# A change to a kernel

A Trainium2 kernel in raw Bass. Each change is traced through the code before it is run; then its result is given, and at the end why.

## The inputs

From the reference program:

~~~python
D_MODEL = 1024
BATCH = 1
SEQ = 1024
DEPTH = 2
DEC_BATCH = 8
DEC_SEQ = 4
PAST_LEN = 4096
PAGE_SIZE = 128
N_MIXERS = 2
HEAD_DIM = 64
A_HEADS = 12
A_KV_HEADS = 4
A_GROUP = A_HEADS // A_KV_HEADS
WINDOW = 128
BLOCK = 128
W_BUF = min(WINDOW, PAST_LEN)
B_WIDTH = 768
B_GROUPS = 4
B_GROUP_DIM = B_WIDTH // B_GROUPS
CHUNK = 128
X_HEADS = 4
X_WIDTH = X_HEADS * HEAD_DIM
N_MEM = 256
D_FF = 2816
CONV_W = 3
N_A = (DEPTH + 1) // 2
N_B = DEPTH // 2
A_Q = A_HEADS * HEAD_DIM
A_KV = A_KV_HEADS * HEAD_DIM
A_IN = A_Q + 2 * A_KV + X_WIDTH
A_OUT = A_Q + X_WIDTH
B_IN = 2 * B_WIDTH + X_WIDTH
B_OUT = B_WIDTH + X_WIDTH
EPS = 1e-6
NEG = -1e30
kernel_name = 'swa_sink_gmlp_chunk_memattn_convffn_step'
~~~

The reference program's inputs, by name, type and shape:

~~~text
x_prompt: float32 [1, 1024, 1024]
x_sample: float32 [8, 4, 1024]
cache_win_k: float32 [1, 8, 128, 4, 64]
cache_win_v: float32 [1, 8, 128, 4, 64]
cache_mem_k: float32 [2, 8, 256, 4, 64]
cache_mem_v: float32 [2, 8, 256, 4, 64]
state_conv: float32 [2, 8, 2, 2816]
mem_prompt: float32 [1, 256, 1024]
norm1_g: float32 [2, 1024]
norm2_g: float32 [2, 1024]
mem_norm_g: float32 [2, 1024]
w_in_a: float32 [1, 1024, 1536]
q_norm_a: float32 [1, 64]
k_norm_a: float32 [1, 64]
sinks_a: float32 [1, 12]
w_out_a: float32 [1, 1024, 1024]
w_in_b: float32 [1, 1024, 1792]
v_norm_b: float32 [1, 768]
w_s_b: float32 [1, 4, 128, 128]
b_s_b: float32 [1, 4, 128]
w_out_b: float32 [1, 1024, 1024]
w_mem_kv: float32 [2, 1024, 512]
xq_norm: float32 [2, 64]
xk_norm: float32 [2, 64]
w_ffn_in: float32 [2, 1024, 5632]
conv_w: float32 [2, 3, 2816]
conv_b: float32 [2, 2816]
w_down: float32 [2, 2816, 1024]
~~~

## The kernel

This version passes the check below. Parts that the changes do not touch are left out, as marked.

~~~python
from contextlib import ExitStack
import concourse.bass as bass
from concourse import mybir
F32 = mybir.dt.float32
F32R = mybir.dt.float32r
ACT = mybir.ActivationFunctionType
ALU = mybir.AluOpType
AX = mybir.AxisListType.X
P = 128
D_MODEL = 1024
KD = D_MODEL // P
SEQ = 1024
# ... lines 13 to 44 left out
ALL_ROW = 20
NSEL = 11
N_SSQ = (KD - 1) * NCH
RING = 4
KEYS_S = BLOCK + TS
def unit_tiles(layer):
    return [8, 9, *range(8), 10, 11] if layer == 0 else [12, 13, *range(6, 12), *range(6)]
def stat_tiles(layer):
    return unit_tiles(layer)[0:10 if layer == 0 else 8]
NORM_ORDER = [*range(24, 30), *range(24)]
STAT_AT = {(3, 0): [0], (3, 1): [1], (3, 2): [2], (4, 1): [3], (5, 1): [4], (6, 1): [5], (7, 1): [6], (8, 1): [7],
           (11, 0): [8, 9]}
MEM_AT = {(6, 2): 2, (7, 0): 5, (7, 2): 3, (8, 0): 6}
SETS_AT = {9: [(0, 4), (1, 0), (1, 4), (2, 0), (2, 4), (3, 0)], 10: [(0, 4), (1, 0), (1, 4), (2, 0), (2, 4), (3, 0)],
           11: [(2, 4), (3, 0)]}
def set_at(u, c, k):
    at = SETS_AT.get(u, [])
    return 6 * (u - 9) + at.index((c, k)) if (c, k) in at else None
def piece(e):
    return e // KD, e % KD
FRONT = [("in", 0), ("in", 1)]
for _u in range(2, IN_A):
    FRONT.append(("in", _u))
    if _u < 6:
        FRONT += [("mem", 2 * (_u - 2)), ("mem", 2 * (_u - 2) + 1)]
X_LANDS = [0, 2, 4, 8, 16]
FRONT_RB = [6, 7, 5]
NORM_BANK = [6, 7, 5]
MEANS_AFTER = [1, 2, 9]
def mean_bank(u, c):
    return 6 + c if c < 2 else 3 * ((u + 1) % 2) + 2
FRONT_X = [(0, 0), (1, 0), (0, 1), (1, 1), (0, 2), (1, 2)]
def item_pairs(layer):
    out = [("mem", p, 2 * b) for p in range(2) for b in range(NB // 2)]
    if layer == 0:
        out += [("swa", q, 2 * b) for q in range(6) for b in range(NB // 2)]
    return out
def item(layer, n):
    kind, q, b = item_pairs(layer)[n // 2]
    return kind, q, b + n % 2
def down_bank(q, last):
    return (3 + (q + 1) % 5) if not last else [0, 1, 2, 6, 7][q] if q < 5 else 3 + q % 5
SAMPLE_AT = (5, 0)
PE_STEPS = ({0: "window scores", 1: "memory scores", 3: "window turn", 4: "new turn", 5: "memory turn",
             6: "window values", 7: "memory values", 8: "first outputs", 9: "last outputs"},
            {0: "memory scores", 3: "memory turn", 4: "memory values", 5: "last outputs"})
ACT_STEPS = ({1: "window exp", 2: "memory exp", 3: "window turn", 4: "new turn", 5: "memory turn",
              6: "window values", 7: "memory values"},
             {1: "memory exp", 3: "memory turn", 4: "memory values"})
DVE_STEPS = ({0: "window top", 1: "memory top", 2: "window sums", 3: "memory sums", 8: "first outputs",
              9: "last outputs"},
             {0: "memory top", 2: "memory sums", 5: "last outputs"})
# ... lines 97 to 102 stand in the diff
    return (8 if layer == 0 else 12) + p
def out_tile(layer, k):
    return k if k < 6 else mem_tile(layer, k - 6)
def hybrid_step(nc, d, o, slopes):
    ctx = ExitStack()
    with ctx:
        cursor = [(nc.sbuf_base + 31) // 32 * 32]
        def size(shape):
            n = 4
            for s in shape[1:]:
                n *= s
            return (n + 31) // 32 * 32
        def put(name, shape, dt=F32):
            t = nc.alloc_sbuf_tensor_at(name, shape, dt, offset=cursor[0])
            cursor[0] += size(shape)
            return t
        def sem(name):
            return ctx.enter_context(nc.semaphore(name))
        x = put("x", [P, KD, T])
        raw = put("raw", [P, 2, D_MODEL])
        w_hi = put("w_hi", [P, 2, D_MODEL], F32R)
        w_lo = put("w_lo", [P, 2, D_MODEL], F32R)
        ident = put("ident", [P, P])
        sel = put("sel", [P, NSEL, 32])
        gain = put("gain", [P, 6, KD])
        hgain = put("hgain", [P, 6])
        qgain = put("qgain", [P, 3])
        vgain = put("vgain", [P, 6])
        cols = put("cols", [P, 8])
        sink_p = put("sink_p", [P, 12])
        sink_s = put("sink_s", [P, 3])
        nsink_p = put("nsink_p", [P, 12])
        nsink_s = put("nsink_s", [P, 3])
        conv_c = put("conv_c", [P, 2, NF, 4])
        state_at = cursor[0]
        state_in = put("state_in", [P, NF, 16])
        state_out_at = cursor[0]
        state_out = put("state_out", [P, NF, 18])
        state_end = cursor[0]
        cursor[0] = state_at
        halves_a = put("halves_a", [P, P])
        ones_a = put("ones_a", [P, P])
        assert cursor[0] <= state_out_at
        cursor[0] = state_end
        mem_k = put("mem_k", [P, 4, N_MEM])
        mem_v = put("mem_v", [P, 2, 2, 256])
        h_at = cursor[0]
        h_hi = put("h_hi", [P, KD, T], F32R)
        h_lo = put("h_lo", [P, KD, T], F32R)
        r_at = cursor[0]
        cursor[0] = h_at
        s_k = put("s_k", [P, 2, DEC_BATCH, KEYS_S])
# ... lines 155 to 214 left out
        p_t = put("p_t", [P, 2, 2 * 2 * P])
# ... lines 216 to 228 left out
        p_t1 = put("p_t1", [P, 2, 2 * 2 * P])
# ... lines 230 to 259 left out
        assert stat_at >= rb_at and hole_end <= rstd_at - size([96, CH])
        rb = put("rb", [P, T])
        assert mix_at + size([P, 2, T]) <= rb_at and gate_at + size([P, 2, T]) <= rb_at
        assert end_a <= top and end_b <= top, (end_a, end_b, top)
        ps = ctx.enter_context(nc.psum_tensor("ps", [P, 8, 512], F32))
        def banks(b, n, width):
            return ps[:, b:b + n, :].rearrange("p b n -> p (b n)")[:, 0:width]
        consts = sem("consts_landed")
        consts2 = sem("sel_t_landed")
        gain_landed = sem("gain_landed")
        x_landed = [sem(f"x_landed{j}") for j in range(len(X_LANDS))]
        mem_landed = sem("mem_landed")
        state_landed = sem("state_landed")
        raw_landed = [sem(f"raw_landed{s}") for s in range(2)]
        hi_cut = sem("hi_cut")
        prepped = sem("units_prepared")
        proj = sem("chunks_projected")
        freed = [sem(f"chunks_taken{s}") for s in range(2)]
        squared = sem("squares_written")
        squared_x = sem("x_squares_written")
        added_x = sem("x_squares_added")
        first_landed, first_hi, first_lo = sem("first_half_landed"), sem("first_half_high"), sem("first_half_low")
        first_scaled = sem("first_units_scaled")
        ssq_added = sem("squares_added")
        ssq_sum = sem("square_sums")
        rooted = sem("roots_written")
        recip = sem("rstd_written")
        ones_made = sem("ones_made")
        sel_cut, z_hi = sem("sel_t_rounded"), sem("z_rstd_high_part")
        spread = sem("rstd_spread")
        rb_taken = sem("rstd_of_tokens_written")
        h_cut = sem("h_high_parts")
        h_ready = sem("h_low_parts")
        outs = sem("outputs_written")
        state_stored = sem("conv_state_written")
        neg = sem("constants_derived")
        v_stored = sem("window_v_stored")
        n_out = [0]
        mem_sqd, mem_add, mem_st, mem_root, mem_rs = (sem(f"mem_{n}") for n in
            ("squared", "squares_added", "stat", "root", "rstd"))
        mem_hc, mem_hr = (sem(f"mem_h_{n}") for n in ("high", "ready"))
        mem_rbt, mem_stored = sem("mem_rstd_of_tokens_written"), sem("mem_v_stored")
        mem_kn, mem_vt = sem("mem_k_normed"), sem("mem_v_turned")
        mem_vd = sem("mem_v_taken")
        mem_ksq = sem("mem_k_squared")
        mem_proj, mem_taken = sem("mem_projected"), sem("mem_projections_taken")
        mx = []
        gate_names = ("gate_in", "masked", "gate_turned", "gate_taken", "gate_mixed", "gate_biased", "gate_mult",
                      "gelud", "z_sq_added")
        local_names = ("z_spread", "turned", "turned_taken", "s_keys", "bias_made", "sink_put", "s_biased")
        for l in range(2):
            names = ("z_sq", "z_stat", "z_root", "z_rstd", "z_spread", "z_normed", "turned", "turned_taken",
# ... lines 312 to 318 stand in the diff
        a_pre, c0_done, conv1, conv_done, silued, c_scaled, g_cut, g_done = (
            [sem(f"{n}{l}") for l in range(2)] for n in
            ("prefix_copied", "conv_started", "conv_tap1", "conv_done", "silu_done", "silu_scaled", "g_high",
             "g_ready"))
        dn_done, dn_added = sem("down_projected"), sem("down_added")
        zeroed = sem("conv_padding_zeroed")
        st_copied = sem("conv_state_copied")
        CONST_LOADS = [("ident", ident), ("sel", sel), ("hgain", hgain), ("vgain", vgain),
                       ("cols", cols), ("sink_p", sink_p), ("sink_s", sink_s), ("conv_c", conv_c),
                       ("nd_p", nd_p), ("nd_s", nd_s)]
        NCONST = len(CONST_LOADS)
        block = ctx.enter_context(nc.Block())
        @block.sync
        def _(sp):
            def load_front(n):
                kind, q = FRONT[n]
                sp.dma_start(raw[:, n % 2], d["w"][S_INA + unit_tiles(0)[q] if kind == "in" else q]).then_inc(raw_landed[n % 2], 16)
            def load_x(j, ks, c):
                cs = slice(c * CH, (c + 1) * CH)
                sp.dma_start(x[:, ks, cs], d["x_t"][:, ks, cs]).then_inc(x_landed[j], 16)
            first = d["w"][S_INA + unit_tiles(0)[0]]
            sp.dma_start(raw[:, 0, 0:D_MODEL // 2], first[:, 0:D_MODEL // 2]).then_inc(first_landed, 16)
            load_x(0, slice(0, 2), 0)
            sp.dma_start(gain[:, :, :], d["gain"]).then_inc(gain_landed, 16)
            sp.dma_start(raw[:, 0, D_MODEL // 2:], first[:, D_MODEL // 2:]).then_inc(raw_landed[0], 16)
            load_x(1, slice(2, 4), 0)
            load_x(2, slice(4, KD), 0)
            load_front(1)
            load_x(3, slice(0, KD), 1)
            load_x(4, slice(0, KD), 2)
            for name, t in CONST_LOADS:
                sp.dma_start(t[:], d[name]).then_inc(consts, 16)
            sp.dma_start(mem_x[:, :, :], d["mem_t"]).then_inc(mem_landed, 16)
            sp.dma_start(sel_t[:, :, :], d["sel_t"]).then_inc(consts2, 16)
            for n in range(2, len(FRONT)):
                sp.wait_ge(prepped, n - 1)
                load_front(n)
            def stream(i0, i1):
                with sp.Fori(i0, i1) as i:
                    for s in range(2):
                        sp.wait_ge(prepped, 2 * i + s - 1)
                        sp.dma_start(raw[:, s:s + 1], d["w"][bass.ds(2 * i + s, 1)].rearrange("o p n -> p o n")) \
                          .then_inc(raw_landed[s], 16)
            stream(S_OUTA // 2, (S_OUTA + 2) // 2)
            m = mx[0]
            sp.wait_ge(proj, 3 * (R_INA + IN_A))
            for i in range(2):
                sp.dma_start(s_k[:, i, :, 0:BLOCK], d["s_k"][:, i]).then_inc(m["caches"], 16)
            sp.dma_start(s_mk[0][:, :, :, :], d["s_mk"][0]).then_inc(m["caches"], 16)
            sp.wait_ge(freed[0], 3 * ((R_INA + IN_A) // 2))
            sp.wait_ge(freed[1], 3 * ((R_INA + IN_A) // 2))
            sp.dma_start(o["win_v_p"], z[:, 10:12, T - BLOCK:T]).then_inc(v_stored, 16)
# ... lines 371 to 388 left out
        def _(pool):
# ... lines 390 to 443 left out
            for l in range(2):
# ... lines 445 to 455 left out
                def normalise(n):
# ... lines 457 to 462 left out
                    ins.then_inc(m["normed"], 1)
# ... lines 464 to 491 left out
                if l == 0:
# ... lines 493 to 500 left out
                    pool.wait_ge(mg["gate_in"], 16 * 4)
                    pool.affine_select(out=ws_t[:, :, :], in_=ws_t[:, :, :], compare_op=ALU.is_ge, fill=0.0, base=0,
                                       pattern=[[0, 4], [1, P]], channel_multiplier=-1).then_inc(mg["masked"], 1)
                    pool.affine_select(out=ws4[:, :, :], in_=ws4[:, :, :], compare_op=ALU.is_ge, fill=0.0, base=0,
                                       pattern=[[0, 4], [1, TS]], channel_multiplier=-1).then_inc(mg["masked"], 1)
# ... lines 506 to 510 left out
        def _(pe):
# ... lines 512 to 527 left out
            def unit(n, r, slot, w=None, early=None, after=None, cut=None, ws=None, inside=None):
                pe.wait_ge(prepped, n + 1)
                for c in range(NCH):
# ... lines 531 to 533 left out
                    if cut is not None:
                        chunk(slot, slot, c, CUT_ORDER[cut][AHEAD if c == 0 else 0:],
                              lambda k: pe.wait_ge(mx[cut]["o_done"], KD * c + CUT_ORDER[cut].index(k) + 1),
# ... lines 537 to 735 left out
            def gate(first_scores):
                m = mx[1]
                tiles = [("s", 0)] + [("p", b) for b in range(NB)]
                pe.wait_ge(m["masked"], 2)
# ... lines 740 to 761 left out
                            pe.wait_ge(freed[1], 3 * ((R_INB + IN_B) // 2))
                        if q == NB:
                            first_scores()
                        out = banks(4 - 2 * (q % 2), 2, 768)
                        ww = ws4 if kind == "s" else ws_t
                        for t in range(6):
                            for half in range(2):
                                grp = (2 * t + half) // 3
                                f0 = t * P + 64 * half
                                if (2 * t) // 3 == (2 * t + 1) // 3:
                                    if half == 0:
                                        mm = pe.matmul(out[:, t * P:t * P + w], vn_tok[0:w, q % 2, f0:f0 + P],
                                                       ww[:, grp, :], start=True, stop=True)
                                else:
                                    mm = pe.matmul(out[64 * half:64 * half + 64, t * P:t * P + w],
                                                   vn_tok[0:w, q % 2, f0:f0 + 64], ww[:, grp, :], start=True, stop=True)
                        mm.then_inc(m["gate_mixed"], 1)
            def prompt_attention(l):
                m = mx[l]
                pairs = item_pairs(l)
                se, pt = (s_exp, p_t) if l == 0 else (s_exp1, p_t1)
                M = len(pairs)
                def scores(n):
                    kind, q, b = item(l, n)
                    if n >= 2:
                        pe.wait_ge(m["ready"] if item(l, n - 2)[0] == "swa" else m["exped"], n - 1)
                    q0 = TS + b * BLOCK
                    for part in range(2):
                        for half in range(2):
                            rows, lanes = slice(64 * half, 64 * half + 64), slice(64 * part, 64 * part + 64)
                            out = ps[lanes, 2 * (n % 2) + half]
                            if kind == "swa":
                                w0, w1 = max(BLOCK if b == 0 else 0, 64 * part), 192 + 64 * part
                                keys = z[rows, 6 + q // 3, q0 - BLOCK + w0:q0 - BLOCK + w1]
                            else:
                                w0, w1 = 0, 256
                                keys = mem_k[rows, 2 * l + q, :]
                            tile = q if kind == "swa" else mem_tile(l, q)
                            mm = pe.matmul(out[:, w0:w1], z[rows, tile, q0 + 64 * part:q0 + 64 * part + 64], keys,
                                           start=True, stop=True)
                    mm.then_inc(m["scored"], 1)
                def first_outputs():
                    pe.wait_ge(prepped, (S_OUTA, S_OUTB)[l] + 1)
                    pe.wait_ge(m["exped"], 2 * M)
                    pe.wait_ge(freed[0], 3 * ((R_OUTA, R_OUTB)[l] // 2))
                    chunk(0, 0, 0, CUT_ORDER[l][0:AHEAD],
                          lambda k: pe.wait_ge(m["o_done"], CUT_ORDER[l].index(k) + 1), last=False)
                def turn(n):
                    kind, q, b = item(l, n)
                    pe.wait_ge(m["normed"], n + 1)
                    if n == 0 and l == 0:
                        pe.wait_ge(m["turned_taken"], 2)
# ... lines 814 to 820 stand in the diff
                            for part in range(2):
                                rows = slice(64 * part, 64 * part + 64)
                                mm = pe.transpose(ps[:, 4 + part, at:at + 64],
                                                  se[rows, n % RING, half, kc * P:(kc + 1) * P], ident[rows, rows])
# ... lines 825 to 831 stand in the diff
                    for kc in range(kc0, 2):
                        for half in range(2):
                            if kind == "swa":
                                g = 2 * (q // 3) + half
                                vals = v_tok[:, b - 1 + kc, g * HD:(g + 1) * HD]
                            else:
                                vals = mem_v[:, l, kc, (2 * q + half) * HD:(2 * q + half + 1) * HD]
                            at = (kc * 2 + half) * P
                            o0 = (n % 2) * P
                            mm = pe.matmul(ps[64 * half:64 * half + 64, 6, o0:o0 + P], vals, pt[:, n % 2, at:at + P],
                                           start=(kc == kc0), stop=(kc == 1))
                    if n % 2 == 1:
                        mm.then_inc(m["pv"], 1)
                def turn_values(q):
                    bank = 4 + q if q < 2 else 7
                    if q >= 2:
                        pe.wait_ge(m["turned_taken"], q + 2)
                    for b in (2 * q, 2 * q + 1):
                        for t in range(2):
                            at = ((b % 2) * 2 + t) * P
                            mm = pe.transpose(ps[:, bank, at:at + P], z[:, 10 + t, TS + b * BLOCK:TS + (b + 1) * BLOCK],
                                              ident[:, :])
                    mm.then_inc(m["turned"], 1)
                def turn_sample_rows():
                    pe.wait_ge(m["z_normed"], 30)
                    for t in range(2):
                        pe.transpose(ps[0:TS, 7, t * P:(t + 1) * P], z[:, 6 + t, 0:TS], ident[:, :])
                    for t in range(2):
                        mm = pe.transpose(ps[0:TS, 7, (2 + t) * P:(3 + t) * P], z[:, 10 + t, 0:TS], ident[:, :])
                    mm.then_inc(m["turned"], 1)
                if l == 0:
                    pe.wait_ge(mem_vd, 2)
                    pe.wait_ge(freed[0], 3 * ((R_INA + IN_A) // 2))
                    pe.wait_ge(freed[1], 3 * ((R_INA + IN_A) // 2))
                    scores(0)
                    scores(1)
                    z_set(14)
                    turn_values(0)
                    turn_values(1)
                    scores(2)
                    scores(3)
                if l == 1:
                    gate(lambda: scores(0))
                    pe.wait_ge(m["gate_biased"], NB)
                for it in range(0 if l == 1 else 2, M + 2):
                    if l == 0 and it == 2:
                        turn(0)
                        turn(1)
                    if it < M and (l == 0 or it > 0):
                        scores(2 * it)
                    if it >= 2 and (l == 1 or it > 2):
                        turn(2 * (it - 2))
                        turn(2 * (it - 2) + 1)
                    if it == M + 1:
                        first_outputs()
                    if it < M:
# ... lines 888 to 1003 left out
        def _(act):
            def scopy(out, in_):
                return act.activation(out, in_, ACT.Copy)
            def high_of_unit(n, slot, dst, free=None, turn=None):
# ... lines 1008 to 1012 left out
                scopy(dst, raw[:, slot]).then_inc(hi_cut, 1)
# ... lines 1014 to 1028 left out
            def front_root(beside):
# ... lines 1030 to 1033 left out
                for c in range(NCH):
                    act.wait_ge(spread, c + 1)
                    scopy(rb[:, c * CH:(c + 1) * CH], ps[:, FRONT_RB[c], 0:CH]).then_inc(rb_taken, 1)
# ... lines 1037 to 1065 left out
            scopy(w_hi[:, 0, 0:D_MODEL // 2], raw[:, 0, 0:D_MODEL // 2]).then_inc(first_hi, 1)
            act.wait_ge(gain_landed, 16)
            for e in range(KD * NCH):
                if e == 2:
                    act.wait_ge(raw_landed[0], 16)
                    scopy(w_hi[:, 0, D_MODEL // 2:], raw[:, 0, D_MODEL // 2:]).then_inc(hi_cut, 1)
                if e == KD:
                    act.wait_ge(raw_landed[1], 16)
                    scopy(w_hi[:, 1, 0:D_MODEL // 2], raw[:, 1, 0:D_MODEL // 2]).then_inc(first_hi, 1)
                    scopy(w_hi[:, 1, D_MODEL // 2:], raw[:, 1, D_MODEL // 2:]).then_inc(hi_cut, 1)
# ... lines 1076 to 1106 left out
            def memory_step(u):
# ... lines 1108 to 1112 left out
                if u in (5, 6):
                    l = u - 5
                    act.wait_ge(mem_vt, l + 1)
                    scopy(mem_v[:, l, :, :], ps[:, 7, :].rearrange("p (k f) -> p k f", k=2)).then_inc(mem_vd, 1)
# ... lines 1117 to 1120 left out
            def sample_step(l, step):
                m = mx[l]
                ss = s_stat if l == 0 else s_stat1
                def spread_batches(at, n, src):
                    dst = sp_pad[:, at:at + n, :].rearrange("p j (c u r) -> p (j c) u r", c=4, u=4)
                    scopy(dst[:, :, 0:4:3, :], src.rearrange("p (q b r) -> p q b r", b=2, r=16)) \
                        .then_inc(m["s_turned_taken"], 1)
                if step == "window exp":
                    act.wait_ge(m["s_max"], 1)
                    for j in range(3):
                        v = s_p[:, j, 0:KEYS_S]
                        act.activation(v, v, ACT.Exp, bias=ss[:, 1, j:j + 1], accum_out=ss[:, 2, j:j + 1])
                    act.activation(ss[:, 4, 0:3], ss[:, 3, 0:3], ACT.Exp).then_inc(m["s_exped"], 1)
                if step == "memory exp":
                    act.wait_ge(m["s_max"], 2 if l == 0 else 1)
                    act.activation(s_p[:, 3, :], ps[:, 7, 0:N_MEM], ACT.Exp, bias=ss[:, 1, 3:4],
                                   accum_out=ss[:, 2, 3:4]).then_inc(m["s_exped"], 1)
                if step == "window turn":
                    act.wait_ge(m["ppad_zeroed"], 1)
                    act.wait_ge(m["s_turned"], 1)
                    spread_batches(0, 3, ps[:, 7, 0:384])
                if step == "new turn":
                    act.wait_ge(m["s_turned"], 2)
                    scopy(sp_new[:, :, :], ps[0:TS, 7, 0:384].rearrange("p (j n) -> p j n", j=3)) \
                        .then_inc(m["s_turned_taken"], 1)
                if step == "memory turn":
                    act.wait_ge(m["ppad_zeroed"], 1)
                    act.wait_ge(m["s_turned"], 3 if l == 0 else 1)
                    spread_batches(3, 2, ps[:, 7, 0:256])
                if step == "window values":
                    act.wait_ge(m["s_pv"], 1)
                    scopy(s_p[:, 0:2, :].rearrange("p j n -> p (j n)"), ps[:, 7, :]).then_inc(m["s_o_taken"], 1)
                if step == "memory values":
                    act.wait_ge(m["s_pv"], 2 if l == 0 else 1)
                    if l == 0:
                        scopy(s_p[:, 2:4, :].rearrange("p j n -> p (j n)"), ps[:, 7, :]).then_inc(m["s_o_taken"], 1)
                    else:
                        scopy(s_p[:, 3, :], ps[:, 7, 256:512]).then_inc(m["s_o_taken"], 1)
            def prompt_attention(l):
                m = mx[l]
                se, pt, st = (s_exp, p_t, stat) if l == 0 else (s_exp1, p_t1, stat1)
                M = len(item_pairs(l))
                def exps(n):
                    kind, q, b = item(l, n)
                    act.wait_ge(m["ready"], n + 1)
                    if l == 1 and n == 0:
                        act.wait_ge(m["gate_mixed"], NB)
                    if l == 1 and n in (1, 2):
                        act.wait_ge(m["gate_mult"], NB + n - 1)
                    if n >= RING:
                        act.wait_ge(m["pturned"], n - RING + 1)
                    w0 = BLOCK if kind == "swa" and b == 0 else 0
                    for half in range(2):
                        if kind == "swa":
                            dst, src, sign = se[:, n % RING, half, w0:257], s_raw[:, n % 2, half, w0:257], -1.0
                        else:
                            dst, src, sign = se[:, n % RING, half, 0:256], ps[:, 2 * (n % 2) + half, 0:256], 1.0
                        ins = act.activation(dst, src, ACT.Exp, bias=st[:, n % 4, 0, half:half + 1], scale=sign,
                                             accum_out=st[:, n % 4, 1, half:half + 1])
                    ins.then_inc(m["exped"], 1)
                def take(n):
                    kind, q, b = item(l, n)
                    b0 = 2 if kind == "swa" and b == 0 else 0
                    if n == 16 and l == 0:
                        act.wait_ge(v_stored, 16)
                    if n % 2 == 0:
# ... lines 1187 to 1192 stand in the diff
                        .then_inc(m["pturned_taken"], 1)
                def cut(e):
                    c, k = e // KD, CUT_ORDER[l][e % KD]
                    if e == 0:
                        act.wait_ge(m["s_pv_taken"], 2 if l == 0 else 1)
                        if l == 1:
                            act.wait_ge(m["gate_mult"], NB + 1)
                    if k >= 6:
                        act.wait_ge(m["o_taken"], 4 * (k - 5))
                    elif l == 0:
                        act.wait_ge(m["o_taken"], 8 + 4 * (k + 1))
                    cs = slice(c * CH, (c + 1) * CH)
                    scopy(h_hi[:, k, cs], z[:, out_tile(l, k), cs]).then_inc(m["o_cut"], 1)
                def take_values(q):
                    act.wait_ge(m["turned"], q + 1 if q < 2 else q + 2)
                    scopy(v_tok[:, 2 * q:2 * q + 2, :].rearrange("p b n -> p (b n)"), ps[:, 4 + q if q < 2 else 7, :]) \
                        .then_inc(m["turned_taken"], 1)
                if l == 0:
                    exps(0)
                    take_values(0)
                    exps(1)
                    take_values(1)
                    exps(2)
                    take(0)
                    take(1)
                    exps(3)
                for it in range(0 if l == 1 else 2, M + 2):
                    if it >= 2 and (l == 1 or it > 2):
                        take(2 * (it - 2))
                        take(2 * (it - 2) + 1)
                    if it < M:
                        exps(2 * it)
                        exps(2 * it + 1)
                    if l == 0 and it == 2:
                        act.wait_ge(m["turned"], 3)
                        scopy(k_tok[:, :], ps[0:TS, 7, 0:256]).then_inc(m["turned_taken"], 1)
                        scopy(v_tok[0:TS, NB, :], ps[0:TS, 7, 256:512]).then_inc(m["turned_taken"], 1)
                    if l == 0 and it in (3, 4):
                        take_values(it - 1)
                    sample_step(l, step_of(ACT_STEPS, l, it))
                    if it >= M:
                        for e in range(4 * (it - M), min(4 * (it - M) + 4, 7)):
                            cut(e)
                for e in range(7, KD * NCH):
                    cut(e)
            def ffn(l):
                r0 = R_FFN[l]
                def tap2(f, r, s, wide):
                    ab = a_buf[:, s]
                    act.wait_ge(freed[0], 3 * r + 3)
                    if wide:
                        act.wait_ge(freed[1], 3 * r - 3)
# ... lines 1245 to 1255 left out
                def high(f, r, s, dn):
                    for c in range(NCH):
# ... lines 1258 to 1261 left out
                        scopy(g_hi[:, s, c * CH:(c + 1) * CH], g_f[:, c * CH:(c + 1) * CH]).then_inc(g_cut[l], 1)
# ... lines 1263 to 1326 left out
            for l in range(2):
# ... lines 1328 to 1330 left out
                if l == 1:
                    norm_root(2, S_INB + 2, r0 + 2)
                    for name, t in (("ws_t", ws_t), ("ws4", ws4), ("bb", bb), ("bb4", bb4)):
                        act.dma_start(t[:, :, :], d[name]).then_inc(m["gate_in"], 16)
                for n, (kind, u) in enumerate(FRONT if l == 0 else [("in", v) for v in range(IN_B)]):
# ... lines 1336 to 1359 left out
                    if l == 0:
                        if u == 5:
                            act.wait_ge(consts2, 16)
                            scopy(sel_r[:, :, :], sel_t[:, 0:SEL_ALL, :]).then_inc(sel_cut, 1)
# ... lines 1364 to 1381 left out
                if l == 1:
                    for n in range(NB + 1):
# ... lines 1384 to 1387 left out
                        scopy(vn_tok[0:w, n % 2, :], banks(6 * (n % 2), 2, 768)[0:w]).then_inc(m["gate_taken"], 1)
# ... lines 1389 to 1440 left out
        def _(dve):
# ... lines 1442 to 1601 left out
                m = mx[0]
                dve.wait_ge(m["z_root"], j + 1)
                dve.reciprocal(rstd[:, :], root[:, :]).then_inc(z_hi, 1)
                dve.wait_ge(z_hi, 2 * j + 1)
                dve.tensor_copy(rstd_hi[:, :], rstd[:, :]).then_inc(z_hi, 1)
                dve.wait_ge(z_hi, 2 * j + 2)
                TT(rstd_lo[:, :], rstd[:, :], rstd_hi[:, :].bitcast(F32), ALU.subtract).then_inc(m["z_rstd"], 1)
            def prompt_attention(l):
                m = mx[l]
                pairs = item_pairs(l)
                st = stat if l == 0 else stat1
                M = len(pairs)
                def sample_queries(j):
                    if j == 0:
                        for i in range(2):
                            ins = dve.tensor_copy(s_k[:, i, :, BLOCK:KEYS_S],
                                                  z[:, 6 + i, 0:TS][:, None, :].to_broadcast([P, DEC_BATCH, TS]))
                        ins.then_inc(m["s_keys"], 1)
                        dve.wait_ge(m["qpad_zeroed"], 1)
                    ins = fill(0, j, lambda i: 3 * i + j)
                    if j == 2:
                        ins.then_inc(m["qpad_filled"], 1)
                def top(n):
                    kind, q, b = item(l, n)
                    s4 = n % 4
                    if n >= 4:
                        dve.wait_ge(m["normed"], n - 3)
                    if kind == "swa":
                        i, j = q // 3, q % 3
                        if n >= 2:
                            dve.wait_ge(m["exped"], n - 1)
                        if b < 2:
                            dve.tensor_copy(s_raw[:, n % 2, :, 256:257],
                                            nsink_p[:, 6 * i + j:6 * i + j + 4:3].rearrange("p (h o) -> p h o", o=1)) \
                                .then_inc(m["sink_put"], 1)
                        if b == 0:
                            dve.wait_ge(m["bias_made"], 2 * q + 2)
                        dve.wait_ge(m["scored"], n + 1)
                        w0 = BLOCK if b == 0 else 0
                        for half in range(2):
                            head = 6 * i + 3 * half + j
                            ins = dve.tensor_tensor_reduce(
                                out=s_raw[:, n % 2, half, w0:256], in0=ps[:, 2 * (n % 2) + half, w0:256],
                                in1=bias[:, q % 2, half, w0:256], scale=-1.0, scalar=nsink_p[:, head:head + 1],
                                op0=ALU.add, op1=ALU.min, accum_out=st[:, s4, 0, half:half + 1])
                        if b < 2:
                            dve.wait_ge(m["sink_put"], 2 * q + b + 1)
                        ins.then_inc(m["ready"], 1)
                    else:
                        dve.wait_ge(m["scored"], n + 1)
                        src = ps[:, 2 * (n % 2):2 * (n % 2) + 2, 0:256]
                        dve.tensor_reduce(st[:, s4, 0, :], src, AX, ALU.max, negate=True).then_inc(m["ready"], 1)
# ... lines 1654 to 1659 stand in the diff
                    dve.wait_ge(m["pv"], p + 1)
                    dve.tensor_copy(z[:, q if kind == "swa" else mem_tile(l, q), t0:t0 + 2 * BLOCK],
                                    ps[:, 6, 0:2 * BLOCK]).then_inc(m["o_taken"], 1)
                def low(e):
                    c, k = e // KD, CUT_ORDER[l][e % KD]
                    cs = slice(c * CH, (c + 1) * CH)
                    dve.wait_ge(m["o_cut"], e + 1)
                    TT(h_lo[:, k, cs], z[:, out_tile(l, k), cs], h_hi[:, k, cs].bitcast(F32), ALU.subtract) \
                        .then_inc(m["o_done"], 1)
                def gate():
                    def bias(q, w):
                        mv = mixed[:, (q + 1) % 2, :].rearrange("p (t n) -> p t n", t=6)[:, :, 0:w]
                        dve.wait_ge(m["gate_mixed"], q + 1)
                        if q >= 2:
                            dve.wait_ge(m["gate_mult"], q - 1)
                        src = banks(4 - 2 * (q % 2), 2, 768).rearrange("p (t n) -> p t n", t=6)[:, :, 0:w]
                        TT(mv, src, (bb4 if q == 0 else bb)[:, :, :], ALU.add).then_inc(m["gate_biased"], 1)
                    def multiply(q, w):
                        t0 = 0 if q == 0 else TS + (q - 1) * BLOCK
                        mv = mixed[:, (q + 1) % 2, :].rearrange("p (t n) -> p t n", t=6)[:, :, 0:w]
                        dve.wait_ge(m["gate_biased"], q + 1)
                        zz = z[:, 0:6, t0:t0 + w]
                        TT(zz, mv, zz, ALU.mult).then_inc(m["gate_mult"], 1)
                    dve.wait_ge(m["gate_in"], 16 * 4)
                    dve.wait_ge(m["gelud"], 12)
                    for q in range(NB + 1):
                        w = TS if q == 0 else BLOCK
                        if q == NB // 2:
                            dve.wait_ge(m["qpad_zeroed"], 1)
                            fill(1, 0, lambda i: 12 + i).then_inc(m["qpad_filled"], 1)
                        if q == NB:
                            top(0)
                        bias(q, w)
                        if q == NB:
                            top(1)
                        multiply(q, w)
                if l == 1:
                    gate()
                if l == 0:
                    top(0)
                    top(1)
                    z_norm(14)
                    scale(0)
                    top(2)
                    scale(1)
                    top(3)
                    dve.wait_ge(m["z_normed"], 30)
                for it in range(0 if l == 1 else 2, M + 3):
                    if 1 <= it <= M:
                        scale(2 * it - 2)
                    if it >= 3:
                        out(it - 3)
                    if it < M and (l == 0 or it > 0):
# ... lines 1713 to 1718 stand in the diff
                        sample_queries(it - 2)
                    sample_step(l, step_of(DVE_STEPS, l, it))
                    if it >= M:
                        for e in range(4 * (it - M), min(4 * (it - M) + 4, 7)):
                            low(e)
                for e in range(7, KD * NCH):
                    low(e)
            def ffn(l):
                r0 = R_FFN[l]
                h = r0 // 2
                v = lambda ap: ap.rearrange("p (b t) -> p b t", b=DEC_BATCH)
                def pieces(f, r, s):
                    ab = a_buf[:, s]
                    cs, cp = c_buf[:, s, 0:TS], c_buf[:, s, TS:T]
                    cc = conv_c[:, l, bass.ds(f, 1), :].rearrange("p o c -> p (o c)")
                    def tap(j, where, s_, val):
                        def run():
                            dve.wait_ge(s_, val)
                            if where == "p":
                                ins = STT(out=cp, in0=ab[:, 48 + j:48 + j + SEQ], scalar=cc[:, j:j + 1], in1=cp,
                                          op0=ALU.mult, op1=ALU.add)
                            else:
                                ins = STT(out=v(cs), in0=v(ab[:, 0:48])[:, :, j:j + DEC_SEQ], scalar=cc[:, j:j + 1],
                                          in1=v(cs), op0=ALU.mult, op1=ALU.add)
                            if j == 1:
                                ins.then_inc(conv1[l], 1)
                            elif where == "s":
                                ins.then_inc(conv_done[l], 1)
                        return run
                    def state():
                        dve.wait_ge(c0_done[l], f + 1)
                        dve.wait_ge(state_landed, 16 * (l + 1))
                        dve.tensor_copy(v(ab[:, 0:48])[:, :, 0:2],
                                        state_in[:, bass.ds(f, 1), :].rearrange("p o (b t) -> p (o b) t",
                                                                                b=DEC_BATCH)).then_inc(a_pre[l], 1)
                        so = state_out[:, bass.ds(f, 1), :]
                        dve.tensor_copy(so[:, :, 0:16].rearrange("p o (b t) -> p (o b) t", b=DEC_BATCH),
                                        v(ab[:, 0:48])[:, :, 4:6])
                        dve.tensor_copy(so[:, :, 16:18].rearrange("p o t -> p (o t)"),
                                        ab[:, 48 + SEQ:50 + SEQ]).then_inc(st_copied, 1)
                    def first():
                        state()
                        tap(1, "p", c0_done[l], f + 1)()
                    def second():
                        tap(1, "s", a_pre[l], f + 1)()
                    return [first, second, tap(0, "p", conv1[l], 2 * f + 2), tap(0, "s", conv1[l], 2 * f + 2)]
                def take(f, r, s, wide):
                    ab = a_buf[:, s]
                    for c in range(NCH):
                        dve.wait_ge(proj, 6 * r + c + 1)
                        if c == 0 and wide:
                            dve.wait_ge(conv_done[l], f - 1)
# ... lines 1771 to 2053 left out
~~~

## The check

Each version is built for the chip and then run in the instruction-level simulator with its race detector on. The run must end, and the outputs must be finite and agree with the reference within bounds. A version can fail by a data race, a semaphore race, a deadlock, NaN or inf, wrong values, a read of memory that it has not written, or a refusal by the build. The simulator fills memory that was never written with NaN and refuses most reads of bytes that still belong to an earlier tile.

## Change 1, to the kernel above

~~~diff
--- before.py
+++ after.py
@@ -97,6 +97,12 @@
 POOL_STEPS = ({2: "window norm", 3: "memory norm"}, {2: "memory norm"})
 AHEAD = 2
 CUT_ORDER = ([6, 7, 0, 1, 2, 3, 4, 5], [0, 1, 2, 3, 4, 5, 6, 7])
+def split(layer, n):
+    return 2 * (1 - layer) <= n < 16
+def by_vector(layer, n):
+    return n % 2 == 1 and split(layer, n)
+def copies(layer, n, vector):
+    return sum(by_vector(layer, e) == vector for e in range(n))
 def step_of(steps, layer, it):
     return steps[layer].get(it - SAMPLE_AT[layer])
 def mem_tile(layer, p):
@@ -312,7 +318,7 @@
                      "caches", "qpad_zeroed", "qpad_filled", "s_scores", "s_biased", "s_max", "s_exped", "s_recip",
                      "s_normed", "s_turned", "s_turned_taken", "ppad_zeroed", "s_pv", "s_o_taken", "s_o_turned", "s_pv_taken",
                      "s_keys", "scored", "bias_made", "sink_put", "ready", "exped", "recip",
-                     "normed", "pturned", "pturned_taken", "pv", "o_taken", "o_cut", "o_done", "gate_in", "masked",
+                     "normed", "pturned", "pturned_taken", "pturned_odd", "pv", "o_taken", "o_cut", "o_done", "gate_in", "masked",
                      "gate_turned", "gate_taken", "gate_mixed", "gate_biased", "gate_mult", "gelud", "z_sq_added")
             mx.append({n: sem(f"{n}{l}") for n in names
                        if n not in (gate_names if l == 0 else local_names)})
@@ -814,7 +820,9 @@
                     if n == 0 and l == 1:
                         pe.wait_ge(m["gate_biased"], NB + 1)
                     if n >= 2 and n % 2 == 0:
-                        pe.wait_ge(m["pturned_taken"], n)
+                        pe.wait_ge(m["pturned_taken"], copies(l, n, False))
+                        if copies(l, n, True):
+                            pe.wait_ge(m["pturned_odd"], copies(l, n, True))
                     for kc in range(1 if kind == "swa" and b == 0 else 0, 2):
                         for half in range(2):
                             at = (n % 2) * 256 + (kc * 2 + half) * 64
@@ -825,7 +833,12 @@
                     mm.then_inc(m["pturned"], 1)
                 def values(n):
                     kind, q, b = item(l, n)
-                    pe.wait_ge(m["pturned_taken"], n + 1)
+                    if split(l, n):
+                        if n % 2 == 0:
+                            pe.wait_ge(m["pturned_taken"], copies(l, n + 2, False))
+                            pe.wait_ge(m["pturned_odd"], copies(l, n + 2, True))
+                    else:
+                        pe.wait_ge(m["pturned_taken"], copies(l, n + 1, False))
                     if n % 2 == 0 and n >= 2:
                         pe.wait_ge(m["o_taken"], n // 2)
                     kc0 = 1 if kind == "swa" and b == 0 else 0
@@ -1187,6 +1200,12 @@
                         act.wait_ge(m["pturned"], n + 2)
                     if n >= 2:
                         act.wait_ge(m["pv"], n // 2)
+                    if split(l, n):
+                        if n % 2 == 0:
+                            scopy(pt[:, :, :].rearrange("p i (b r k) -> p i b r k", r=2, k=64)[:, :, :, 0, :]
+                                  .rearrange("p i b k -> p (i b) k"), ps[:, 4, :].rearrange("p (b k) -> p b k", k=64)) \
+                                .then_inc(m["pturned_taken"], 1)
+                        return
                     at = (n % 2) * 256
                     scopy(pt[:, n % 2, b0 * P:4 * P].rearrange("p (b r k) -> p r b k", r=2, k=64),
                           ps[:, 4:6, at + 64 * b0:at + 256].rearrange("p r (b k) -> p r b k", k=64)) \
@@ -1654,6 +1673,15 @@
                 def scale(n):
                     dve.wait_ge(m["exped"], n + 1)
                     dve.reciprocal(st[:, n % 4, 2, :], st[:, n % 4, 1, :]).then_inc(m["recip"], 1)
+                def take_odd(n):
+                    if not by_vector(l, n):
+                        return
+                    dve.wait_ge(m["pturned"], n + 1)
+                    if n >= 2:
+                        dve.wait_ge(m["pv"], n // 2)
+                    dve.tensor_copy((p_t if l == 0 else p_t1)[:, :, :].rearrange("p i (b r k) -> p i b r k", r=2, k=64)
+                                    [:, :, :, 1, :].rearrange("p i b k -> p (i b) k"),
+                                    ps[:, 5, :].rearrange("p (b k) -> p b k", k=64)).then_inc(m["pturned_odd"], 1)
                 def out(p):
                     kind, q, b = pairs[p]
                     t0 = TS + b * BLOCK
@@ -1713,6 +1741,8 @@
                         top(2 * it)
                     if 1 <= it <= M:
                         scale(2 * it - 1)
+                    if 2 <= it < M + 2:
+                        take_odd(2 * (it - 2) + 1)
                     if it < M and (l == 0 or it > 0):
                         top(2 * it + 1)
                     if l == 0 and 2 <= it < 5:
~~~

### Trace

1. The hunks in order.
 - Helpers `split`, `by_vector`, `copies`: layer 0 splits items 2..15, layer 1 splits items 0..15.
 - Names: `pturned_odd`, one semaphore per layer.
 - PE `turn`: the wait that frees banks 4 and 5 now counts on two semaphores.
 - PE `values`: the wait for `pt` is altered.
 - ACT `take`: for split items one copy of bank 4 into the r=0 blocks of both `pt` halves; odd items return.
 - DVE `take_odd`: one copy of bank 5 into the r=1 blocks, increments `pturned_odd`.
 - DVE loop: `take_odd(2*(it-2)+1)` stands between `scale(2*it-1)` and `top(2*it+1)`.

2. Which items are split? `item_pairs` lists 2 x 4 memory pairs first, so items 0..15 are "mem" in both layers (the loops over `NB // 2` and the two `first`-style block pairs fit NB = 8). Layer 0 has M = 32, layer 1 has M = 8. No windowed item with `kc0 = 1` is split. The full-bank copies therefore meet only full items: kc 0..1, half 0..1, 64 columns each, 256 columns per item and 512 per pair, on 128 partitions. Every column read has been written.

3. Addressing. PE writes `ps[:, 4 + part, at:at + 64]` with `at = (n % 2) * 256 + (kc * 2 + half) * 64`. Bank column block j = 4i + b holds item parity i, block b. The destination view `p i (b r k)` with r fixed has strides 512 for i and 128 for b; 4 x 128 = 512, so `(i b)` merges evenly into 8 blocks of 64. Item i, block b, part r lands at i*512 + b*128 + r*64. The old copy put bank 4+r at that same place, and `values` reads `at = (kc*2+half)*P` in steps of 128. Values match.

4. Operand legality. Both copies read one PSUM tensor and write F32 SBUF, with 512 elements on each side. The Trainium skill lets VectorE read PSUM and SBUF is its ordinary output. `p_t` and `p_t1` are `put` with the default F32.

5. ACT count. Layer 0: takes 0 and 1 give 2; takes 2, 4, ..14 give one each (9 after item 15); from 16 on each gives one. `copies(0, 4, False)` = {0,1,2} = 3, `copies(0, 16, False)` = 9, `copies(0, 18, False)` = 11. Layer 1: `copies(1, 2, False)` = 1, `copies(1, 16, False)` = 8. These equal the increments. DVE count: layer 0 `copies(0, 4, True)` = 1 and `copies(0, 16, True)` = 7; layer 1 ends at 8. `take_odd` runs for it = 2..M+1, thus n = 1, 3, ..2M-1, and skips n = 1 in layer 0, as `by_vector(0, 1)` is false because 2 <= 1 fails.

6. Can PE overwrite a bank being copied? `turn(4)`, layer 0, waits `pturned_taken` 3 and `pturned_odd` 1, which are the copies of pair 2,3. `turn(2)` waits 2 and skips the odd wait, since pair 0,1 was taken by ACT alone. `turn(16)` waits 9 and 7. Odd turns follow their even turn in PE order and use other columns of the freed banks. Bank 4 is read only by ACT and bank 5 only by DVE in a split pair, so no two engines share a bank. PE's value products write bank 6.

7. Is `pt` read too early? `values(2)` waits `copies(0, 4, False)` = 3 and odd 1; `values(3)` waits nothing, but the earlier wait on the same engine covers the full pair. `values(0)` and `values(1)` in layer 0 wait 1 and 2. `values(16)` waits 10, take 16. `values(14)` in layer 1 waits 8 and 8. All correct.

8. Is `pt` overwritten too early? DVE at n = 3 waits `pv` 3//2 = 1, the end of pair 0,1. That also orders ACT's two earlier whole-item writes before it, since PE waited for them. At n = 15 it waits `pv` 7. ACT `take(16)` waits `pv` 8, and those products waited for `pturned_odd` 7, so DVE's last write precedes ACT's write of both parts. ACT and DVE writes within a pair interleave in 64-element blocks without a shared byte.

9. The first DVE write of layer 1, n = 1, waits for no `pv`. Could `p_t1` overlay gate data? Its addresses are partly left out. The write waits `pturned` 2; `turn(0)` waits `gate_biased` NB+1, reached after all gate products, for which DVE itself waited through `gate_mixed`. `vn_tok` has thus been read. `mixed` is read by DVE's own earlier multiplies. The old ACT writer stood behind the same `pturned` 2, so DVE lacks only orders that ACT had with itself, and ACT's `vn_tok` writes are covered by the chain above.

10. Does `take_odd` read before both turns? It waits `pturned` n+1: for n = 3, value 4, and each turn increments once. ACT's even take waits n+2 = 4. Equal and correct.

11. Deadlock. DVE at `it` needs `turn(2it-3)`, which needs `normed` 2it-2, behind `recip` of `scale(2it-3)`, run at it-1. PE's `scores(2it)`, ahead of the turns, needs `exped` 2it-1 from ACT iteration it-1 (or an earlier `ready`). `turn(2it-4)` needs the copies of pair it-3, made at it-1. The `pv` wait it-2 is for pair it-3, and `out(it-3)` earlier in the same iteration already waits that value. `values` of pair it-2 needs `o_taken` it-2, which `out(it-3)` gives before `take_odd`. `top(2it+1)` follows `take_odd`, and no turn of this iteration needs it. In layer 1, it = 9, `turn(15)` precedes `first_outputs()`, so `take_odd(15)` does not depend on it.

12. Could the sample work close a cycle? The DVE sample step stands after `take_odd`. Pool "window norm" in layer 0 falls at it = 7 and presumably needs DVE's sums of it = 7, while `take_odd(11)` needs Pool's `normalise(11)`. `scale(11)` runs at DVE it = 6, so Pool can do item 11 then; Pool's loop order is left out. PE's position of `values` and sample steps is left out too. `sample_queries` run at it 2..4, before the samples begin at 5.

13. Semaphores: about 152 can be counted from the printed lists, 154 with two more. Whether a left-out line waits on a `pturned_taken` total cannot be seen.

14. Weighing. The riskiest access is DVE's write of the r=1 blocks beside ACT's r=0 write and PE's reads; `dve.wait_ge(m["pv"], n // 2)` and the `pturned_odd` wait in `values` close it. The counts, banks and orders agree, so a pass is forecast, with the left-out Pool order as the remaining risk.

Verdict before the run: it passes the check (chance of passing: 88 in 100).

### Result

The version passed the check. It also gave the right result on a Trainium2 chip.

## Why change 1 passed

A near version failed with a data race:

~~~text
PsumBankConflict: PSUM bank conflict (core 0): DVE READ(ps) and the earlier Activation READ(ps) both use PSUM bank 4, partitions 0-31, and nothing orders them: the earlier instruction is Activation instruction #131 and engine DVE is only synchronized with Activation instructions through #128.
Prior Instruction I-9368 : ACT Activation wait:S[pv0]>=1 out=[dt.float32@p_t_107_set:[[1024, 128], [64, 2], [128, 4], [1, 64]]] in=[dt.float32@ps_set+2048:[[4096, 128], [512, 2], [1, 256]], 0, 1, 0] func=ActivationFunctionType.Copy  update:S[pturned_taken0]++1
[cut]
~~~

From that version to this one:

~~~diff
--- before.py
+++ after.py
@@ -98,6 +98,8 @@
 AHEAD = 2
 CUT_ORDER = ([6, 7, 0, 1, 2, 3, 4, 5], [0, 1, 2, 3, 4, 5, 6, 7])
+def split(layer, n):
+    return 2 * (1 - layer) <= n < 16
 def by_vector(layer, n):
-    return n % 2 == 1 and n < 16 and n >= (3 if layer == 0 else 1)
+    return n % 2 == 1 and split(layer, n)
 def copies(layer, n, vector):
     return sum(by_vector(layer, e) == vector for e in range(n))
@@ -832,6 +834,8 @@
                 def values(n):
                     kind, q, b = item(l, n)
-                    if by_vector(l, n):
-                        pe.wait_ge(m["pturned_odd"], copies(l, n + 1, True))
+                    if split(l, n):
+                        if n % 2 == 0:
+                            pe.wait_ge(m["pturned_taken"], copies(l, n + 2, False))
+                            pe.wait_ge(m["pturned_odd"], copies(l, n + 2, True))
                     else:
                         pe.wait_ge(m["pturned_taken"], copies(l, n + 1, False))
@@ -1190,6 +1194,4 @@
                 def take(n):
                     kind, q, b = item(l, n)
-                    if by_vector(l, n):
-                        return
                     b0 = 2 if kind == "swa" and b == 0 else 0
                     if n == 16 and l == 0:
@@ -1199,4 +1201,10 @@
                     if n >= 2:
                         act.wait_ge(m["pv"], n // 2)
+                    if split(l, n):
+                        if n % 2 == 0:
+                            scopy(pt[:, :, :].rearrange("p i (b r k) -> p i b r k", r=2, k=64)[:, :, :, 0, :]
+                                  .rearrange("p i b k -> p (i b) k"), ps[:, 4, :].rearrange("p (b k) -> p b k", k=64)) \
+                                .then_inc(m["pturned_taken"], 1)
+                        return
                     at = (n % 2) * 256
                     scopy(pt[:, n % 2, b0 * P:4 * P].rearrange("p (b r k) -> p r b k", r=2, k=64),
@@ -1672,7 +1680,7 @@
                     if n >= 2:
                         dve.wait_ge(m["pv"], n // 2)
-                    dve.tensor_copy((p_t if l == 0 else p_t1)[:, 1, :].rearrange("p (b r k) -> p r b k", r=2, k=64),
-                                    ps[:, 4:6, 256:512].rearrange("p r (b k) -> p r b k", k=64)) \
-                        .then_inc(m["pturned_odd"], 1)
+                    dve.tensor_copy((p_t if l == 0 else p_t1)[:, :, :].rearrange("p i (b r k) -> p i b r k", r=2, k=64)
+                                    [:, :, :, 1, :].rearrange("p i b k -> p (i b) k"),
+                                    ps[:, 5, :].rearrange("p (b k) -> p b k", k=64)).then_inc(m["pturned_odd"], 1)
                 def out(p):
                     kind, q, b = pairs[p]
~~~

The easiest place to break was the PSUM side of the shared work. ScalarE and VectorE now copy one pair of turned items at the same time, and nothing orders the two copies. What keeps this right is the split by bank. For split items ACT reads `ps[:, 4, :]` and DVE reads `ps[:, 5, :]`, so the two engines never share a bank in a pair. Before a later pair's turns rewrite either bank after a split pair, the even `turn` waits for both `pturned_taken` and `pturned_odd`.

The near version split by item instead. ACT copied the even item and DVE the odd one from `ps[:, 4:6, 256:512]`. The bytes were disjoint, but both copies touched banks 4 and 5. The message names this: a DVE read and ACT instruction #131 "both use PSUM bank 4". The printed ACT input spans two banks, 256 columns each. The rule comes from the message and from the Trainium skill's PSUM page: two engines on one bank and quadrant at once collide, two reads included, even at disjoint columns.

Since each copy now serves both items, `values` at an even split n waits `copies(l, n + 2, False)` and `copies(l, n + 2, True)` before it reads `pt`.

The trace in hindsight. The forecast was right, and step 6 decided it: "Bank 4 is read only by ACT and bank 5 only by DVE in a split pair". Steps 5 and 7 recount correctly: `copies(0, 16, False)` = 9, `copies(0, 18, False)` = 11, and `values(16)` waits 10.

Step 11 holds too: `turn(15)` precedes `first_outputs()` in PE order, and the `pv` wait of `take_odd(15)` is 7, met by pair 6.

Steps 9, 12 and 13 rested partly on left-out lines: the place of `p_t1`, Pool's loop order and the unseen waits. The pass settles those doubts for the simulator, and the correct chip run agrees.

To carry over. When a PSUM copy is shared between ScalarE and VectorE with nothing ordering the two, check that they read different banks (or quadrants), not merely different columns. Then check that each consumer waits for both engines' copies.
